# A change to a kernel

A Trainium2 kernel in raw Bass. Each change is traced through the code before it is run; then its result is given, and at the end why.

## The inputs

From the reference program:

~~~python
D_MODEL = 1024
BATCH = 1
SEQ = 256
DEPTH = 2
N_META = 16
N_EVEN = (DEPTH + 1) // 2
N_ODD = DEPTH // 2
EPS = 1e-5
D_SSD = D_MODEL // 2
SSD_HEADDIM = 64
SSD_HEADS = D_SSD // SSD_HEADDIM
SSD_GROUPS = 2
SSD_STATE = 128
SSD_CONV = 5
SSD_CHUNK = 128
SSD_CONV_DIM = D_SSD + 2 * SSD_GROUPS * SSD_STATE
D_DIFF = D_MODEL // 2
DIFF_HEADDIM = 64
DIFF_HEADS = D_DIFF // (2 * DIFF_HEADDIM)
ROPE_THETA = 500000.0
ROPE_DIM = DIFF_HEADDIM // 4
Q_BLOCK = 128
IN_AB = D_SSD + SSD_CONV_DIM + 2 * SSD_HEADS + 3 * D_DIFF
D_HYENA = D_MODEL
HYENA_SHORT = 3
HYENA_BANDS = 16
HYENA_EMB = 2 * HYENA_BANDS + 1
HYENA_FILTER_WIDTH = 64
HYENA_SHIFT = 0.05
HYENA_TARGET = 1e-2
HYENA_FAST_DECAY = 0.3
HYENA_SLOW_DECAY = 1.5
D_FF = 2816
N_EXPERTS = 8
TOP_K = 2
D_FF_EXPERT = 3584
kernel_name = 'hybrid_ssd_diffattn_hyena_moe_encoder'
F32 = jnp.float32
~~~

The reference program's inputs, by name, type and shape:

~~~text
x: float32 [1, 256, 1024]
meta_tokens: float32 [16, 1024]
norm_mix_even: float32 [1, 1024]
w_in_ab: float32 [1, 1024, 3088]
ssd_conv_w: float32 [1, 5, 1024]
ssd_conv_b: float32 [1, 1024]
ssd_a_log: float32 [1, 2, 8]
ssd_dt_bias: float32 [1, 2, 8]
ssd_d: float32 [1, 2, 8]
ssd_norm_w: float32 [1, 512]
diff_lambda: float32 [1, 4, 64]
diff_subln_w: float32 [1, 128]
w_out_ab: float32 [1, 1024, 1024]
norm_ffn_even: float32 [1, 1024]
ffn_w_gate: float32 [1, 1024, 2816]
ffn_w_up: float32 [1, 1024, 2816]
ffn_w_down: float32 [1, 2816, 1024]
norm_mix_odd: float32 [1, 1024]
hy_w_in: float32 [1, 1024, 3072]
hy_b_in: float32 [1, 3072]
hy_conv_w: float32 [1, 3, 3072]
hy_conv_b: float32 [1, 3072]
hy_f_w1: float32 [1, 33, 64]
hy_f_b1: float32 [1, 64]
hy_f_w2: float32 [1, 64, 64]
hy_f_b2: float32 [1, 64]
hy_f_w3: float32 [1, 64, 64]
hy_f_b3: float32 [1, 64]
hy_f_w4: float32 [1, 64, 2048]
hy_f_freq: float32 [1, 3, 64]
hy_skip: float32 [1, 1024]
hy_w_out: float32 [1, 1024, 1024]
hy_b_out: float32 [1, 1024]
norm_ffn_odd: float32 [1, 1024]
moe_router: float32 [1, 1024, 8]
moe_w_gate: float32 [1, 8, 1024, 3584]
moe_w_up: float32 [1, 8, 1024, 3584]
moe_w_down: float32 [1, 8, 3584, 1024]
final_norm: float32 [1024]
~~~

## The kernel

This version passes the check below. Parts that the changes do not touch are left out, as marked.

~~~python
from contextlib import ExitStack
import math
import numpy as np
# ... lines 4 to 9 stand in the diff
ACT = mybir.ActivationFunctionType
AX = mybir.AxisListType
P = 128
D = 1024
KT = D // P
SEQ = 256
META = 16
T = SEQ + META
# ... lines 18 to 22 left out
FF = 2816
FFT = FF // P
FEXP = 3584
NE = 8
HY = 3 * D
# ... lines 28 to 36 stand in the diff
ROUND = 12582912.0
C_NME, C_CW, C_CB, C_SNW, C_SUB, C_NFE, C_NMO, C_BIN, C_SKIP, C_BOUT, C_A = 0, 8, 48, 56, 60, 61, 69, 77, 101, 109, 117
# ... lines 39 to 45 stand in the diff
    K_AT[_name] = (_at, _n)
    _at += _n
K_ALL = _at
K_FIRST = K_AT["uf"][0]
def shape_constants():
    f32 = np.float32
    c = np.zeros((P, K_ALL), f32)
    def put(name, a):
        at, n = K_AT[name]
        c[:a.shape[0], at:at + n] = a.reshape(a.shape[0], n)
# ... lines 56 to 63 left out
    pos = np.arange(T, dtype=f32)
# ... lines 65 to 79 left out
    put("cf", tiles(np.cos(w).astype(f32)))
    put("sf", tiles(np.sin(w).astype(f32)))
    put("ci", tiles((np.cos(w[META:]).T / T).astype(f32)))
    put("si", tiles((np.sin(w[META:]).T / T).astype(f32)))
    us = (np.arange(SEQ)[:, None] < np.arange(SEQ)[None, :]).astype(f32)
# ... lines 85 to 92 stand in the diff
    ang = (f32(2.0 * math.pi) * pos / f32(T))[:, None] * bands[None, :]
    zpos = np.ascontiguousarray(np.concatenate([t[:, None], np.cos(ang), -np.sin(ang)], axis=-1).T.astype(f32))
    lo, hi = math.log(1e-2) / 1.5, math.log(1e-2) / 0.3
    deltas = np.abs(np.linspace(lo, hi, D, dtype=f32))
    window = (np.exp(-t[:, None] * deltas[None, :]) + f32(0.05)).astype(f32)
    return {"k_table": c, "k_sel8": sel8, "k_zpos": zpos, "k_window": np.ascontiguousarray(tiles(window))}
class Steps:
    def __init__(self, eng, chain):
        self.eng, self.chain, self.count, self.i, self.per = eng, chain, {}, None, {}
    def __call__(self, ins, sem=None):
        sem = self.chain if sem is None else sem
        ins.then_inc(sem, 1)
        n = self.count[id(sem)] = self.count.get(id(sem), 0) + 1
        self.eng.wait_ge(sem, n if self.i is None or id(sem) not in self.per else self.per[id(sem)] * self.i + n)
    def credit(self, sem, n):
        self.count[id(sem)] = self.count.get(id(sem), 0) + n
    def loop(self, i, per):
        self.i, self.per = i, {id(s): k for s, k in per}
        self.start = dict(self.count)
    def end(self, times):
        for s, k in self.per.items():
            assert self.count.get(s, 0) - self.start.get(s, 0) == k, (self.count.get(s, 0), self.start.get(s, 0), k)
            self.count[s] = self.start.get(s, 0) + k * times
        self.i = None
def tile_order():
    order = []
    def add(group, first, n=1):
        order.extend((group, k) for k in range(first, first + n))
# ... lines 121 to 158 left out
    add("vspec", 0, 12)
    add("inv", 0, 8)
    add("ho", 0, 8)
    add("ss4", 0)
# ... lines 163 to 169 stand in the diff
CREDIT = {"hy": 8, "gate": 4, "up": 4}
def trunk(nc, A, out):
    ctx = ExitStack()
    with ctx:
        sems = {}
        def sem(name):
            if name not in sems:
                sems[name] = ctx.enter_context(nc.semaphore(name))
            return sems[name]
        def sb(name, shape, dt=F32):
            return ctx.enter_context(nc.sbuf_tensor(name, shape, dt))
        ps = [ctx.enter_context(nc.psum_tensor(f"ps{i}", [P, 512], F32)) for i in range(8)]
        hT = sb("hT", [P, KT, T])
# ... lines 183 to 191 left out
        eps = sb("eps", [P, 1])
        bcast = sb("bcast", [P, 16 + 16 + 256 + 16 + 4])
        lam = sb("lam", [P, 8])
        wdt = sb("wdt", [P, KT, 16])
# ... lines 196 to 204 stand in the diff
            return a.rearrange("p (a b) -> p a b", a=dims[0]) if dims else a
# ... lines 206 to 212 stand in the diff
            n = a * (b or 1) * (c or 1)
            assert at + n <= arena_n, (at, n)
            v = arena[:, at:at + n]
            if c:
                return v.rearrange("p (a b c) -> p a b c", a=a, b=b)
            return v.rearrange("p (a b) -> p a b", a=a) if b else v
# ... lines 219 to 245 left out
        KR = area(0, 3, D)
        KI = area(3072, 3, D)
        kfb = area(6144, 3, 2 * D)
        KE = area(12288, 3, D)
        KO = area(15360, 3, D)
# ... lines 251 to 254 left out
        pad = area(12672, 8, T + 2)
        vtok = area(14864, 3, D)
        YR = area(17936, 3, D)
        YI = area(21008, 3, D)
# ... lines 259 to 279 stand in the diff
            return ps[n % 8]
        def used(group):
            return sem("used_" + group)
        block = ctx.enter_context(nc.Block())
# ... lines 284 to 317 left out
        slot_in = [sem(f"slot{i}_in") for i in range(RING)]
        def slot(n, k=KT):
            return ring[:, n % RING, 0:k * 256].rearrange("p (k n) -> p k n", k=k)
        moe = {n: A[n] for n in ("moe_w_gate", "moe_w_up", "moe_w_down")}
        @block.sync
        def _(sp):
            for n, (src, k) in enumerate(stream):
                if n >= RING:
                    sp.wait_ge(sem("tile_ready"), NUMBER[last_tile(n - RING)] + 1)
                if n == B_FF + 8:
                    sp.dma_start(win, A["k_window"]).then_inc(sem("window_in"), 16)
# ... lines 329 to 354 stand in the diff
            for tt in range(2):
                sp.wait_ge(sem("out_ready"), 2 * tt + 2)
                sp.dma_start(out[0, tt * P:(tt + 1) * P, :], osb2[:, tt, :]).then_inc(sem("out_done"), 16)
            sp.wait_ge(sem("out_done"), 32)
        @block.gpsimd
        def _(pool):
            g = Steps(pool, sem("pool_chain"))
            g(nc.gpsimd.memset(ones[:], 1.0), sem("pool_consts"))
            g(nc.gpsimd.memset(eps[:], EPS), sem("pool_consts"))
            g(nc.gpsimd.memset(zero16[:], 0.0), sem("pool_consts"))
# ... lines 365 to 372 left out
            for k in range(6):
# ... lines 374 to 376 left out
                g(nc.gpsimd.tensor_tensor(YR[0:n, k // 2, c], prod[0:n, 0, :], prod[0:n, 1, :], ALU.subtract), sem("spec_ready"))
                g(nc.gpsimd.tensor_tensor(YI[0:n, k // 2, c], prod[0:n, 2, :], prod[0:n, 3, :], ALU.add), sem("spec_ready"))
        @block.scalar
        def _(act):
            a = Steps(act, sem("act_chain"))
            act.dma_start(ktab[:, 0:K_FIRST], A["k_table"][:, 0:K_FIRST]).then_inc(sem("ident_in"), 16)
            act.dma_start(xtok, A["x"][0].rearrange("(t p) d -> p t d", p=P)).then_inc(sem("x_in"), 16)
            act.dma_start(mtok[0:META, :], A["meta_tokens"]).then_inc(sem("x_in"), 16)
# ... lines 385 to 402 left out
            for which, at, src in rows:
                act.dma_start(prow[at:at + src.shape[0], which, :], src).then_inc(sem("param_in"), 16)
# ... lines 405 to 412 left out
            act.dma_start(d_in, A["ssd_d"].rearrange("e a h -> e (a h)").partition_broadcast(P)).then_inc(sem("dt_in"), 16)
# ... lines 414 to 420 left out
            def copy(group, k, dst, part=P, cols=slice(0, T), scale=1.0):
                t = ready(act, group, k)
                a(nc.scalar.activation(dst, t[0:part, cols], ACT.Copy, scale=scale), used(group))
# ... lines 424 to 426 left out
            def square(lo, hi, toks=slice(0, T)):
                a(nc.scalar.activation(sq[:, lo:hi, toks], hT[:, lo:hi, toks], ACT.Square), sem("act_squares"))
# ... lines 429 to 550 left out
            a(nc.scalar.activation(kfb[0:META, 2, :], kfb[0:META, 2, :], ACT.Abs), sem("kabs_ready"))
            for k in range(12):
                ft, half = k // 4, k % 2
                n = TOKS[ft][1]
                dst = KR if k % 4 < 2 else KI
# ... lines 556 to 561 left out
            with act.Fori(0, 3) as i:
                a.loop(i, [(used("hy"), 8), (sem("tap0_ready"), 8)])
                for b in range(8):
# ... lines 565 to 570 left out
                    a(nc.scalar.activation(hyc[:, bass.ds(j, 1), :].rearrange("p a t -> p (a t)"), pad[:, b, 0:T], ACT.Identity,
                                           bias=par[:, bass.ds(j + C_HCB, 1)], scale=par[:, bass.ds(j + C_HCW, 1)]), sem("tap0_ready"))
                a.end(3)
            for k in range(6):
                tt, half = k // 2, k % 2
# ... lines 576 to 578 left out
            square(0, 4, slice(META, T))
            t = ready(act, "ss4", 0)
            a(nc.scalar.activation(rstd[:, 0:SEQ], t[:, 0:SEQ], ACT.Sqrt, bias=eps[:, 0:1], scale=1.0 / D), used("ss4"))
            act.wait_ge(sem("logit_shift"), 1)
# ... lines 583 to 614 stand in the diff
        def _(dve):
            v = Steps(dve, sem("dve_chain"))
            V = nc.vector
            def mult_add(out_, in0, scalar, in1, s=None, op0=ALU.mult, op1=ALU.add):
                v(V.scalar_tensor_tensor(out=out_, in0=in0, scalar=scalar, in1=in1, op0=op0, op1=op1), s)
# ... lines 620 to 628 left out
            V.memset(crd[:, 0:1], 0.0).then_inc(used("up"), CREDIT["up"])
            V.memset(crd[:, 1:2], 0.0).then_inc(sem("taps_ready"), 8)
# ... lines 631 to 638 left out
            v(V.tensor_reduce(lam[:, 1:2], lam_in[:, 128:192], AX.X, ALU.add), sem("lam_sums"))
# ... lines 640 to 643 left out
            for j in range(8):
# ... lines 645 to 650 left out
                for k in range(1, CONV):
                    mult_add(c, xp[:, j, k:k + T], w(k), c, sem("conv_ready") if k == CONV - 1 else None)
# ... lines 653 to 656 left out
            mult_add(dtw[:, 1, :], dtw[:, 0, :], -1.0, dtw[:, 0, :], sem("dt_raw"), ALU.mult, ALU.max)
            dve.wait_ge(sem("dt_log"), 1)
            mult_add(dtw[:, 4, :], dtw[:, 0, :], 0.0, dtw[:, 3, :], sem("dt_ready"), ALU.max, ALU.add)
            for tt in range(3):
                mult_add(dtw[:, 5, 16 * tt:16 * tt + 16], dtw[:, 4, 16 * tt:16 * tt + 16], -1.0, dtw[:, 7, 0:16], sem("a_vec_ready"), ALU.mult, ALU.mult)
# ... lines 662 to 666 left out
            for h in range(HEADS):
# ... lines 668 to 673 left out
                v(V.tensor_tensor(m[0:META, 2, :], m[0:META, 2, :], RB[0:META, h % 2, 2, :], ALU.add), sem("decay_sum"))
# ... lines 675 to 681 left out
                v(V.tensor_tensor(m[0:META, 2, :], m[0:META, 2, :], wt[0:META, 2, :], ALU.mult), sem("m_ready"))
# ... lines 683 to 691 left out
            for g in range(2):
                dve.wait_ge(used("gss"), g + 1)
                v(V.reciprocal(sq[:, 4 + g, :], sq[:, 4 + g, :]))
                for k in range(2 * g, 2 * g + 2):
                    mult_add(cat[:, k, :], ysb[:, k, :], par[:, C_SNW + k:C_SNW + k + 1], sq[:, 4 + g, :], sem("cat_ready"), ALU.mult, ALU.mult)
# ... lines 697 to 728 left out
            for k in range(4):
                dve.wait_ge(used("oss"), k + 1)
                v(V.reciprocal(sq[:, 4 + k, :], sq[:, 4 + k, :]))
                mult_add(cat[:, 4 + k, :], osb[:, k, :], lam[:, 5:6], sq[:, 4 + k, :], sem("cat_ready"), ALU.mult, ALU.mult)
# ... lines 733 to 738 left out
            V.memset(crd[:, 2:3], 0.0).then_inc(used("gate"), CREDIT["gate"])
# ... lines 740 to 755 left out
                v(V.tensor_tensor(hT[:, j, :], hT[:, j, :], t[:, 0:T], ALU.add), used("down"))
# ... lines 757 to 773 left out
            for pp, ts in ((P, slice(0, 2)), (META, slice(2, 3))):
                v(V.tensor_tensor(KE[0:pp, ts, :], kfb[0:pp, ts, 0:D], kfb[0:pp, ts, D:2 * D], ALU.add))
                v(V.tensor_tensor(KO[0:pp, ts, :], kfb[0:pp, ts, 0:D], kfb[0:pp, ts, D:2 * D], ALU.subtract), sem("keo_ready"))
            dve.wait_ge(sem("kabs_ready"), 1)
            for pp, ts in ((P, slice(0, 2)), (META, slice(2, 3))):
                v(V.tensor_tensor(kfb[0:pp, ts, 0:D], kfb[0:pp, ts, 0:D], kfb[0:pp, ts, D:2 * D], ALU.add), sem("kabs_sum"))
# ... lines 780 to 784 left out
            V.memset(crd[:, 4:5], 0.0).then_inc(used("hy"), CREDIT["hy"])
            v.credit(sem("taps_ready"), 8)
            with dve.Fori(0, 3) as i:
                v.loop(i, [(sem("taps_ready"), 8), (sem("dve_chain"), 8)])
                for b in range(8):
# ... lines 790 to 793 left out
                    mult_add(o, pad[:, b, 2:2 + T], par[:, bass.ds(j + C_HCW + 48, 1)], o, sem("taps_ready"))
                v.end(3)
            v(V.tensor_tensor(hyc[:, 8:16, :], hyc[:, 8:16, :], hyc[:, 0:8, :], ALU.mult), sem("v_ready"))
            for k in range(6):
                ft, half = k // 2, k % 2
# ... lines 799 to 807 left out
                v(V.tensor_tensor(prod[0:n, 2, :], KR[0:n, ft, c], ti[0:n, :], ALU.mult), sem("prod_ready"))
            for j in range(8):
                t = ready(dve, "inv", j)
                v(V.tensor_scalar(ytmp[:, 0, :], hyc[:, 8 + j, META:T], par[:, C_SKIP + j:C_SKIP + j + 1], None, ALU.mult))
# ... lines 812 to 827 stand in the diff
            for tt in range(2):
                l = lg[:, NE * tt:NE * tt + NE]
                l_f = l.rearrange("p (a f) -> p a f", a=1).to_broadcast([P, NE, NE])
                l_e = l.rearrange("p (e a) -> p e a", a=1).to_broadcast([P, NE, NE])
# ... lines 832 to 834 left out
                v(V.tensor_scalar(sh[:, NE * tt:NE * tt + NE], l, m1[:, tt:tt + 1], None, ALU.subtract), sem("logit_shift") if tt == 1 else None)
# ... lines 836 to 840 left out
            v(V.tensor_scalar(pick, rank, 1.5, None, ALU.is_lt), sem("pick_ready"))
            dve.wait_ge(sem("gate_exp"), 1)
            v(V.tensor_tensor(ex, ex, pick, ALU.mult))
            for tt in range(2):
# ... lines 845 to 917 stand in the diff
            f = Steps(dve, sem("final_chain"))
            f(V.reciprocal(rstd[:, 0:SEQ], rstd[:, 0:SEQ]))
            for k in range(KT):
                f(V.scalar_tensor_tensor(out=xn[:, k, 0:SEQ], in0=hT[:, k, META:T], scalar=par[:, C_FIN + k:C_FIN + k + 1],
                                         in1=rstd[:, 0:SEQ], op0=ALU.mult, op1=ALU.mult), sem("final_xn"))
            for k in range(4):
                dve.wait_ge(sem("final_turn"), k + 1)
                f(V.tensor_copy(osb2[:, k // 2, 512 * (k % 2):512 * (k % 2) + 512], ps[1 + k][:, :]), sem("out_ready"))
        @block.tensor
        def _(pe):
            def open_tile(group, k):
                n = NUMBER[(group, k)]
                if n >= 8:
                    g, j = ORDER[n - 8]
                    if g == "vspec":
                        pe.wait_ge(sem("prod_ready"), 2 * j + 2)
                    else:
                        pe.wait_ge(used(g), j + 1 + CREDIT.get(g, 0))
                return ps[n % 8]
            def close(ins):
                ins.then_inc(sem("tile_ready"), 1)
            def mm(o, l, r, start=True, stop=True):
                return nc.tensor.matmul(o, l, r, start=start, stop=stop)
            def turn(o, src, n=P):
                return nc.tensor.transpose(o, src, ident[0:n, 0:n])
            def arrived(n):
                pe.wait_ge(slot_in[n % RING], 16 * (n // RING + 1))
# ... lines 945 to 1056 left out
                    o = open_tile("at", 3 * h + kt)
# ... lines 1058 to 1100 left out
                        o2 = [open_tile("down", 2 * b + j) for j in range(2)]
# ... lines 1102 to 1122 left out
            for k in range(12):
                f0, nf = TOKS[k // 4]
                table, src = (CF, KE) if k % 4 < 2 else (SF, KO)
# ... lines 1126 to 1143 left out
            with pe.Fori(0, 3) as i:
                for b in range(4):
                    n = B_HY + b
                    pe.wait_ge(slot_in[n % RING], 16 * (n // RING + 1) + 16 * i)
# ... lines 1148 to 1162 left out
            for k in range(12):
                f0, nf = TOKS[k // 4]
                half = k // 2 % 2
# ... lines 1166 to 1195 left out
            o = open_tile("pos", 0)
            pick = rt[:, 64:80]
            for tt in range(2):
                for st in range(2):
                    mm(o[:, NE * tt:NE * tt + NE], US[:, st, P * tt:P * tt + P], pick[:, NE * st:NE * st + NE], st == 0, st == 1)
# ... lines 1201 to 1277 stand in the diff
            last.then_inc(sem("final_ss"), 1)
            pe.wait_ge(sem("final_xn"), KT)
            for k in range(4):
                for c in range(4):
# ... lines 1282 to 1303 left out
~~~

## The check

Each version is built for the chip and then run in the instruction-level simulator with its race detector on. The run must end, and the outputs must be finite and agree with the reference within bounds. A version can fail by a data race, a semaphore race, a deadlock, NaN or inf, wrong values, a read of memory that it has not written, or a refusal by the build. The simulator fills memory that was never written with NaN and refuses most reads of bytes that still belong to an earlier tile.

## Change 1, to the kernel above

~~~diff
--- before.py
+++ after.py
@@ -4,6 +4,7 @@
 import concourse.bass as bass
 from concourse import mybir
 F32 = mybir.dt.float32
+F32R = mybir.dt.float32r
 BF16 = mybir.dt.bfloat16
 I32 = mybir.dt.int32
 ALU = mybir.AluOpType
@@ -28,9 +29,10 @@
 SHORT = 3
 RING = 4
 SLOT = 11 * 256
-CAP = 96
+CAP = 128
 STAGES = FEXP // 256
-ITEMS = 2 * NE
+LATER = 2 * SEQ // (CAP + 1)
+ITEMS = NE + LATER
 LAMBDA_INIT = 0.8 - 0.6 * math.exp(-0.3 * 0)
 TWO_PI_A = 6.28125
 TWO_PI_B = 2.0 * math.pi - TWO_PI_A
@@ -39,7 +41,8 @@
 C_HCW, C_HCB, C_NFO, C_FIN, C_B = 128, 200, 224, 232, 240
 C_FV = 256
 K_SIZES = [("ident", P), ("perm", P), ("cos", T), ("sin", T), ("uf", 3 * T), ("ub", 3 * T), ("cf", 3 * T), ("sf", 3 * T),
-           ("ci", 3 * SEQ), ("si", 3 * SEQ), ("us", 2 * SEQ), ("iota", CAP), ("tri", NE * NE), ("cand", 2 * ITEMS)]
+           ("ci", 3 * SEQ), ("si", 3 * SEQ), ("us", 2 * SEQ), ("iota", CAP), ("tri", NE * NE),
+           ("nth", LATER * NE), ("expert", LATER * NE)]
 K_AT = {}
 _at = 0
 for _name, _n in K_SIZES:
@@ -85,8 +88,8 @@
     put("us", us.reshape(2, P, SEQ).transpose(1, 0, 2))
     put("iota", np.tile(np.arange(CAP, dtype=f32), (P, 1)))
     put("tri", np.tile((np.arange(NE)[:, None] > np.arange(NE)[None, :]).astype(f32).reshape(1, -1), (P, 1)))
-    cand = np.stack([np.tile(np.arange(NE), 2), np.repeat([CAP, 2 * CAP], NE)]).astype(f32)
-    put("cand", np.tile(cand.reshape(1, -1), (P, 1)))
+    put("nth", np.tile(np.repeat(np.arange(LATER), NE).astype(f32), (P, 1)))
+    put("expert", np.tile(np.tile(np.arange(NE), LATER).astype(f32), (P, 1)))
     sel8 = np.repeat(np.eye(HEADS, dtype=f32), P, axis=1)
     t = pos / f32(T - 1)
     bands = np.linspace(1e-4, 15, 16, dtype=f32)
@@ -163,7 +166,6 @@
     add("logit", 0)
     add("xk", 0, 4)
     add("pos", 0)
-    add("gt", 0, 4)
     return order
 ORDER = tile_order()
 NUMBER = {key: n for n, key in enumerate(ORDER)}
@@ -196,9 +198,31 @@
         fw1 = sb("fw1", [33, 64])
         fw23 = sb("fw23", [64, 2, 64])
         router = sb("router", [P, KT, NE])
-        ring = sb("ring", [P, RING, SLOT])
+        crd = sb("crd", [P, 16])
+        zero16 = sb("zero16", [P, 512], BF16)
+        tabf = sb("tabf", [1, 16])
+        tab = sb("tab", [1, 16], I32)
         arena_n = 25344
-        arena = sb("arena", [P, arena_n])
+        with ExitStack() as early:
+            arena = early.enter_context(nc.sbuf_tensor("arena", [P, arena_n], F32))
+            ring = early.enter_context(nc.sbuf_tensor("ring", [P, RING, SLOT], F32))
+        with ExitStack() as early:
+            raw = early.enter_context(nc.sbuf_tensor("raw", [P, 2, 3, 2048], F32))
+        w_lo = sb("w_lo", [P, 2, 3, 2048], F32R)
+        w_hi = sb("w_hi", [P, 2, 3, 2048], F32R)
+        xg_hi = sb("xg_hi", [P, KT, CAP], F32R)
+        xg_lo = sb("xg_lo", [P, KT, CAP], F32R)
+        eh_hi = sb("eh_hi", [P, 2, 2, CAP], F32R)
+        eh_lo = sb("eh_lo", [P, 2, 2, CAP], F32R)
+        xtk = sb("xtk", [P, 2, D])
+        ye = sb("ye", [P, D])
+        esg = sb("esg", [P, 2, 256])
+        eh = sb("eh", [P, 2, 256])
+        SEL = sb("SEL", [P, 2, CAP])
+        SELG = sb("SELG", [P, 2, CAP])
+        GT = sb("GT", [P, SEQ])
+        rt = sb("rt", [P, 1024])
+        osb2 = sb("osb2", [P, 2, D])
         def const(name, *dims):
             at, n = K_AT[name]
             a = ktab[:, at:at + n]
@@ -206,7 +230,7 @@
         ident, perm, cosT, sinT = const("ident"), const("perm"), const("cos"), const("sin")
         UF, UB, CF, SF = (const(n, 3) for n in ("uf", "ub", "cf", "sf"))
         CI, SI, US = const("ci", 3), const("si", 3), const("us", 2)
-        iota, tri, cand = const("iota"), const("tri", NE), const("cand", 2)
+        iota, tri, nth, expert = const("iota"), const("tri", NE), const("nth", LATER), const("expert", LATER)
         dt_bias, a_log, lam_in = bcast[:, 0:16], bcast[:, 16:32], bcast[:, 32:288]
         d_in, dskip = bcast[:, 288:304], bcast[:, 304:308]
         def area(at, a, b=None, c=None):
@@ -259,21 +283,6 @@
         prod = area(12672, 4, 512)
         invn = area(24080, 8)
         ytmp = area(24088, 2, SEQ)
-        ering = area(0, 2, 3 * 2048)
-        SEL = area(12288, 2, ITEMS, CAP)
-        SELG = area(15360, 2, ITEMS, CAP)
-        GT = area(18432, ITEMS, SEQ)
-        xtk = ring[:, 0, 0:2048].rearrange("p (a b) -> p a b", a=2)
-        xg = ring[:, 1, 0:KT * CAP].rearrange("p (a b) -> p a b", a=KT)
-        ye = ring[:, 1, 1024:2048]
-        esg = ring[:, 2, 0:384].rearrange("p (a b) -> p a b", a=2)
-        eh = ring[:, 2, 384:768].rearrange("p (a b) -> p a b", a=2)
-        rt = ring[:, 2, 768:2816]
-        osb2 = ring[:, 3, 0:2048].rearrange("p (a b) -> p a b", a=2)
-        crd = sb("crd", [P, 16])
-        zero16 = sb("zero16", [P, 512], BF16)
-        tabf = sb("tabf", [1, 16])
-        tab = sb("tab", [1, 16], I32)
         def ready(eng, group, k):
             n = NUMBER[(group, k)]
             eng.wait_ge(sem("tile_ready"), n + 1)
@@ -329,26 +338,40 @@
                     sp.dma_start(fw4[0:64, :], A["hy_f_w4"][0]).then_inc(sem("window_in"), 16)
                 sp.dma_start(slot(n, k), src).then_inc(slot_in[n % RING], 16)
             sp.wait_ge(sem("hyena_done"), 1)
-            def item(i, e):
-                with sp.Fori(0, STAGES // 2) as q:
-                    for p in range(2):
-                        s = 14 * i + 2 * q + p
-                        g = ering[:, p, 0:2048].rearrange("p (k n) -> p k n", k=KT)
-                        u = ering[:, p, 2048:4096].rearrange("p (k n) -> p k n", k=KT)
-                        d = ering[:, p, 4096:6144].rearrange("p (k n) -> p k n", k=2)
-                        sp.wait_ge(sem("gu_done"), s + 1)
-                        for w, dst in (("moe_w_gate", g), ("moe_w_up", u)):
-                            src = moe[w][0, bass.ds(e, 1), :, bass.ds(512 * q + 256 * p, 256)]
-                            sp.dma_start(dst, src.rearrange("e (k p) n -> p (e k) n", p=P)).then_inc(sem(f"gu_in{p}"), 16)
-                        sp.wait_ge(sem("down_done"), s + 1)
-                        src = moe["moe_w_down"][0, bass.ds(e, 1), bass.ds(512 * q + 256 * p, 256), :]
-                        sp.dma_start(d, src.rearrange("e (k p) n -> p (e k) n", p=P)).then_inc(sem(f"d_in{p}"), 16)
-            with sp.Fori(0, NE) as i:
+            def load(part, i, e, q, p, wait):
+                if wait:
+                    sp.wait_ge(sem(f"{part}_used"), 14 * i + 2 * q + p - 1)
+                c = bass.ds(512 * q + 256 * p, 256)
+                name = {"g": "moe_w_gate", "u": "moe_w_up", "d": "moe_w_down"}[part]
+                src = moe[name][0, bass.ds(e, 1), c, :] if part == "d" else moe[name][0, bass.ds(e, 1), :, c]
+                at = "gud".index(part)
+                dst = raw[:, p, at, :].rearrange("p (k n) -> p k n", k=2 if part == "d" else KT)
+                sp.dma_start(dst, src.rearrange("e (k p) n -> p (e k) n", p=P)).then_inc(sem(f"{part}_in{p}"), 16)
+            def item(i, e, first=False):
+                for p in range(2):
+                    load("g", i, e, 0, p, not first)
+                    load("u", i, e, 0, p, not first)
+                load("d", i, e, 0, 0, not first)
+                load("g", i, e, 1, 0, True)
+                load("u", i, e, 1, 0, True)
+                load("d", i, e, 0, 1, not first)
+                load("g", i, e, 1, 1, True)
+                load("u", i, e, 1, 1, True)
+                load("d", i, e, 1, 0, True)
+                with sp.Fori(0, STAGES // 2 - 2) as q:
+                    load("g", i, e, q + 2, 0, True)
+                    load("u", i, e, q + 2, 0, True)
+                    load("d", i, e, q + 1, 1, True)
+                    load("g", i, e, q + 2, 1, True)
+                    load("u", i, e, q + 2, 1, True)
+                    load("d", i, e, q + 2, 0, True)
+                load("d", i, e, STAGES // 2 - 1, 1, True)
+            item(0, 0, True)
+            with sp.Fori(1, NE) as i:
                 item(i, i)
-            sp.wait_ge(sem("later_count"), 1)
-            more = sp.value_load(tab[0:1, 0:1], min_val=0, max_val=NE)
+            sp.wait_ge(sem("later_table"), 1)
+            more = sp.value_load(tab[0:1, 0:1], min_val=0, max_val=LATER)
             with sp.If(more > 0):
-                sp.wait_ge(sem("later_table"), 1)
                 with sp.Fori(0, more) as j:
                     e = sp.value_load(tab[0:1, bass.ds(j + 1, 1)], min_val=0, max_val=NE - 1)
                     item(j + NE, e)
@@ -583,32 +606,56 @@
             a(nc.scalar.activation(rt[:, 32:48], rt[:, 16:32], ACT.Exp), sem("gate_exp"))
             for k in range(4):
                 copy("xk", k, xtk[:, k // 2, 512 * (k % 2):512 * (k % 2) + 512], P, slice(0, 512))
-            for k in range(4):
-                copy("gt", k, GT[0:CAP, 2 * k:2 * k + 2, :].rearrange("p a b -> p (a b)"), CAP, slice(0, 512))
-            def item(i):
-                act.wait_ge(sem("gather_ready"), 2 * i + 2)
-                a(nc.scalar.activation(xg[:, 4:8, :].rearrange("p a b -> p (a b)"), ps[7][:, 0:4 * CAP], ACT.Copy), sem("xg_act"))
-                with act.Fori(0, STAGES // 2) as q:
+            def high(part, i, q, p):
+                act.wait_ge(sem(f"{part}_in{p}"), 16 * (7 * i + q + 1))
+                at = "gud".index(part)
+                nc.scalar.activation(w_hi[:, p, at, :], raw[:, p, at, :], ACT.Copy).then_inc(sem(f"{part}_high"), 1)
+            def silu(n, p):
+                act.wait_ge(sem("u_used"), n + 1)
+                nc.scalar.activation(esg[:, p, :], ps[p][:, 0:256], ACT.Silu).then_inc(sem("sg_ready"), 1)
+            def turned_high(n, p):
+                act.wait_ge(sem("turned"), n + 1)
+                nc.scalar.activation(eh_hi[:, p].rearrange("p a b -> p (a b)"), ps[2 + p][:, 0:256], ACT.Copy).then_inc(sem("eh_high"), 1)
+            def half_ye(i):
+                act.wait_ge(sem("ye_ready"), i)
+                nc.scalar.activation(ye[:, 512:1024], ps[5][:, :], ACT.Copy).then_inc(sem("ye_act"), 1)
+            def item(i, first=False):
+                high("g", i, 0, 0)
+                if not first:
+                    turned_high(14 * i - 1, 1)
+                high("u", i, 0, 0)
+                for half in range(2):
+                    act.wait_ge(sem("gather_ready"), 2 * i + half + 1)
+                    nc.scalar.activation(xg_hi[:, 4 * half:4 * half + 4, :].rearrange("p a b -> p (a b)"), ps[6 + half][:, :],
+                                         ACT.Copy).then_inc(sem("xg_high"), 1)
+                high("g", i, 0, 1)
+                if not first:
+                    half_ye(i)
+                high("u", i, 0, 1)
+                with act.Fori(0, STAGES // 2 - 1) as q:
                     for p in range(2):
-                        act.wait_ge(sem("gu_done"), 14 * i + 2 * q + p + 3)
-                        nc.scalar.activation(esg[:, p, :], ps[p][:, 0:2 * CAP], ACT.Silu).then_inc(sem("sg_ready"), 1)
-                act.wait_ge(sem("ye_ready"), i + 1)
-                a(nc.scalar.activation(ye[0:CAP, 512:1024], ps[5][0:CAP, :], ACT.Copy), sem("ye_act"))
-            with act.Fori(0, NE) as i:
-                a.loop(i, [(sem("xg_act"), 1), (sem("ye_act"), 1)])
+                        silu(14 * i + 2 * q + p, p)
+                        high("d", i, q, p)
+                        turned_high(14 * i + 2 * q + p, p)
+                        high("g", i, q + 1, p)
+                        high("u", i, q + 1, p)
+                silu(14 * i + 12, 0)
+                high("d", i, 6, 0)
+                turned_high(14 * i + 12, 0)
+                silu(14 * i + 13, 1)
+                high("d", i, 6, 1)
+                act.wait_ge(sem("gt_turned"), i + 1)
+                nc.scalar.activation(GT[:], ps[2][:, 256:512], ACT.Copy).then_inc(sem("gt_ready"), 1)
+            item(0, True)
+            with act.Fori(1, NE) as i:
                 item(i)
-                a.end(NE)
-            act.wait_ge(sem("later_count"), 1)
-            more = act.value_load(tab[0:1, 0:1], min_val=0, max_val=NE)
+            act.wait_ge(sem("later_table"), 1)
+            more = act.value_load(tab[0:1, 0:1], min_val=0, max_val=LATER)
             with act.If(more > 0):
-                for k in range(4):
-                    act.wait_ge(sem("later_gt"), k + 1)
-                    a(nc.scalar.activation(GT[0:CAP, NE + 2 * k:NE + 2 * k + 2, :].rearrange("p a b -> p (a b)"), ps[2 + k % 2][0:CAP, :],
-                                           ACT.Copy), sem("later_gt_used"))
                 with act.Fori(0, more) as j:
-                    a.loop(j, [(sem("xg_act"), 1), (sem("ye_act"), 1)])
                     item(j + NE)
-                    a.end(1)
+            turned_high(14 * more + (14 * NE - 1), 1)
+            half_ye(more + NE)
             act.wait_ge(sem("final_ss"), 1)
             a(nc.scalar.activation(rstd[:, 0:SEQ], ps[0][:, 0:SEQ], ACT.Sqrt, bias=eps[:, 0:1], scale=1.0 / D), sem("final_root"))
         @block.vector
@@ -812,16 +859,17 @@
                 mult_add(ytmp[:, 1, :], t[:, 0:SEQ], invn[:, j:j + 1], ytmp[:, 0, :], used("inv"))
                 v(V.tensor_tensor(xn[:, j, 0:SEQ], ytmp[:, 1, :], hyc[:, 16 + j, META:T], ALU.mult), sem("yh_ready"))
             v(V.memset(crd[:, 5:6], 0.0), sem("hyena_done"))
-            V.memset(crd[:, 6:7], 0.0).then_inc(sem("gu_done"), 2)
-            V.memset(crd[:, 7:8], 0.0).then_inc(sem("down_done"), 2)
             for j in range(8):
                 t = ready(dve, "ho", j)
                 mult_add(hT[:, j, META:T], t[:, 0:SEQ], par[:, C_BOUT + j:C_BOUT + j + 1], hT[:, j, META:T], used("ho"), ALU.add, ALU.add)
             square(4, 8, sem("dve_squares"), slice(META, T))
             norm("ss4", C_NFO, slice(META, T), sem("xn4_ready"))
             lg, sh, ex = rt[:, 0:16], rt[:, 16:32], rt[:, 32:48]
-            rank, pick, gatev, posm = rt[:, 48:64], rt[:, 64:80], rt[:, 80:96], rt[:, 96:112]
+            rank, pick = rt[:, 48:64], rt[:, 64:80]
             m1 = rt[:, 112:128]
+            NI = ITEMS + 1
+            place, gatev = rt[:, 384:384 + 2 * NI], rt[:, 416:416 + 2 * NI]
+            place3, gate3 = place.rearrange("p (t i) -> p t i", t=2), gatev.rearrange("p (t i) -> p t i", t=2)
             gt_, eq_ = rt[:, 128:256], rt[:, 256:384]
             t = ready(dve, "logit", 0)
             v(V.tensor_copy(lg, t[:, 0:16]), used("logit"))
@@ -845,73 +893,109 @@
                 e = slice(NE * tt, NE * tt + NE)
                 v(V.tensor_reduce(m1[:, 2 + tt:3 + tt], ex[:, e], AX.X, ALU.add))
                 v(V.reciprocal(m1[:, 4 + tt:5 + tt], m1[:, 2 + tt:3 + tt]))
-                v(V.tensor_scalar(gatev[:, e], ex[:, e], m1[:, 4 + tt:5 + tt], None, ALU.mult))
+                v(V.tensor_scalar(gatev[:, NI * tt:NI * tt + NE], ex[:, e], m1[:, 4 + tt:5 + tt], None, ALU.mult))
             t = ready(dve, "pos", 0)
-            mult_add(posm, t[:, 0:16], 1.0, pick, None, ALU.add, ALU.mult)
-            v(V.tensor_scalar(posm, posm, -1.0, None, ALU.add))
-            flag, fpos, ek = rt[:, 384:400], rt[:, 400:416], rt[:, 416:432]
-            v(V.tensor_scalar(flag[:, 0:8], t[:, 16:24], float(CAP) + 0.5, None, ALU.is_gt))
-            v(V.tensor_scalar(flag[:, 8:16], t[:, 16:24], 2.0 * CAP + 0.5, None, ALU.is_gt), used("pos"))
+            v(V.memset(place, -1.0))
+            mult_add(place3[:, :, 0:NE], t[:, 0:16].rearrange("p (t e) -> p t e", t=2), 1.0,
+                     pick.rearrange("p (t e) -> p t e", t=2), None, ALU.add, ALU.mult)
+            v(V.tensor_scalar(place3[:, :, 0:NE], place3[:, :, 0:NE], -1.0, None, ALU.add))
+            def column(table, tt, i):
+                return table[:, NI * tt + i:NI * tt + i + 1] if isinstance(i, int) else table[:, bass.ds(i + NI * tt, 1)]
+            def select(i):
+                for tt in range(2):
+                    V.tensor_scalar(SEL[:, tt, :], iota, column(place, tt, i), None, ALU.is_equal).then_inc(sem("sel_ready"), 1)
+            select(0)
+            flag, nth_at, hit, prod3, place2 = (rt[:, a:a + n] for a, n in ((448, 8), (456, 8), (464, 24), (488, 24), (512, 16)))
+            hit3, prod3 = hit.rearrange("p (k e) -> p k e", k=LATER), prod3.rearrange("p (k e) -> p k e", k=LATER)
+            def over_k(a):
+                return a.rearrange("p (k e) -> p k e", k=1).to_broadcast([P, LATER, NE])
+            v(V.tensor_scalar(flag, t[:, 16:24], float(CAP) + 0.5, None, ALU.is_gt), used("pos"))
             v(V.tensor_reduce(tabf[0:1, 0:1], flag[0:1, :], AX.X, ALU.add))
-            v(V.tensor_copy(tab[0:1, 0:1], tabf[0:1, 0:1]), sem("later_count"))
-            for e in range(NE):
+            v(V.tensor_tensor_scan(nth_at, flag, flag, 0.0, ALU.add, ALU.bypass))
+            v(V.tensor_tensor(nth_at, nth_at, flag, ALU.subtract))
+            v(V.tensor_tensor(hit3, over_k(nth_at), nth, ALU.is_equal))
+            v(V.tensor_tensor(hit3, hit3, over_k(flag), ALU.mult))
+            v(V.tensor_tensor(prod3, hit3, expert, ALU.mult))
+            v(V.tensor_reduce(tabf[0:1, 1:1 + LATER], prod3[0:1], AX.X, ALU.add))
+            v(V.tensor_copy(tab[0:1, 0:1 + LATER], tabf[0:1, 0:1 + LATER]), sem("later_table"))
+            v(V.tensor_scalar(place2.rearrange("p (t e) -> p t e", t=2), place3[:, :, 0:NE], -float(CAP), None, ALU.add))
+            for tt in range(2):
+                v(V.tensor_tensor(prod3, hit3, over_k(place2[:, NE * tt:NE * tt + NE]), ALU.mult))
+                v(V.tensor_reduce(place3[:, tt, NE:ITEMS], prod3, AX.X, ALU.add))
+                v(V.tensor_tensor(prod3, hit3, over_k(gatev[:, NI * tt:NI * tt + NE]), ALU.mult))
+                v(V.tensor_reduce(gate3[:, tt, NE:ITEMS], prod3, AX.X, ALU.add))
+            def low(part, i, q, p):
+                dve.wait_ge(sem(f"{part}_high"), 14 * i + 2 * q + p + 1)
+                at = "gud".index(part)
+                V.tensor_tensor(w_lo[:, p, at, :], raw[:, p, at, :], w_hi[:, p, at, :].bitcast(F32), ALU.subtract).then_inc(sem(f"{part}_split"), 1)
+            def hidden(n, p):
+                dve.wait_ge(sem("sg_ready"), n + 1)
+                V.tensor_tensor(eh[:, p, :], esg[:, p, :], ps[p][:, 256:512], ALU.mult).then_inc(sem("h_ready"), 1)
+            def turned_low(n, p):
+                dve.wait_ge(sem("eh_high"), n + 1)
+                V.tensor_tensor(eh_lo[:, p].rearrange("p a b -> p (a b)"), ps[2 + p][:, 0:256],
+                                eh_hi[:, p].rearrange("p a b -> p (a b)").bitcast(F32), ALU.subtract).then_inc(sem("eh_split"), 1)
+            def half_ye(i):
+                dve.wait_ge(sem("ye_ready"), i)
+                V.tensor_copy(ye[:, 0:512], ps[4][:, :]).then_inc(sem("ye_dve"), 1)
+            def add_result(i, c):
+                dve.wait_ge(sem("comb_ready"), 4 * i - 4 + c + 1)
+                V.tensor_tensor(hT[:, 2 * c:2 * c + 2, META:T], hT[:, 2 * c:2 * c + 2, META:T],
+                                ps[6 + c % 2][:, :].rearrange("p (a b) -> p a b", a=2), ALU.add).then_inc(sem("comb_used"), 1)
+            def stage(i, q, p, ahead=True, turn_too=True):
+                low("d", i, q, p)
+                if turn_too:
+                    turned_low(14 * i + 2 * q + p, p)
+                if ahead:
+                    low("g", i, q + 1, p)
+                    low("u", i, q + 1, p)
+            def item(i, first=False):
+                low("g", i, 0, 0)
+                if not first:
+                    turned_low(14 * i - 1, 1)
+                low("u", i, 0, 0)
+                for half in range(2):
+                    dve.wait_ge(sem("xg_high"), 2 * i + half + 1)
+                    k = slice(4 * half, 4 * half + 4)
+                    V.tensor_tensor(xg_lo[:, k, :].rearrange("p a b -> p (a b)"), ps[6 + half][:, :],
+                                    xg_hi[:, k, :].rearrange("p a b -> p (a b)").bitcast(F32), ALU.subtract).then_inc(sem("xg_split"), 1)
+                low("g", i, 0, 1)
+                if not first:
+                    half_ye(i)
+                low("u", i, 0, 1)
+                hidden(14 * i, 0)
+                if not first:
+                    add_result(i, 0)
+                    add_result(i, 1)
+                stage(i, 0, 0)
+                hidden(14 * i + 1, 1)
+                if not first:
+                    add_result(i, 2)
+                    add_result(i, 3)
                 for tt in range(2):
-                    c = NE * tt + e
-                    v(V.tensor_scalar(SELG[:, tt, e, :], iota, posm[:, c:c + 1], gatev[:, c:c + 1], ALU.is_equal, ALU.mult), sem("selg_ready"))
-            for e in range(NE):
-                for tt in range(2):
-                    c = NE * tt + e
-                    v(V.tensor_scalar(SEL[:, tt, e, :], iota, posm[:, c:c + 1], None, ALU.is_equal), sem("sel_ready"))
-            V.memset(crd[:, 8:9], 0.0).then_inc(sem("comb_used"), 4)
-            v.credit(sem("comb_used"), 4)
-            def item(i):
-                dve.wait_ge(sem("gather_ready"), 2 * i + 1)
-                V.tensor_copy(xg[:, 0:4, :].rearrange("p a b -> p (a b)"), ps[6][:, 0:4 * CAP]).then_inc(sem("xg_dve"), 1)
-                with dve.Fori(0, STAGES // 2) as q:
+                    V.tensor_scalar(SELG[:, tt, :], iota, column(place, tt, i), column(gatev, tt, i), ALU.is_equal, ALU.mult).then_inc(sem("selg_ready"), 1)
+                select(i + 1)
+                stage(i, 0, 1)
+                with dve.Fori(0, STAGES // 2 - 2) as q:
                     for p in range(2):
-                        dve.wait_ge(sem("sg_ready"), 14 * i + 2 * q + p + 1)
-                        V.tensor_tensor(eh[:, p, :], esg[:, p, :], ps[p][:, 2 * CAP:4 * CAP], ALU.mult).then_inc(sem("h_ready"), 1)
-                dve.wait_ge(sem("ye_ready"), i + 1)
-                v(V.tensor_copy(ye[0:CAP, 0:512], ps[4][0:CAP, :]), sem("ye_dve"))
-                for c, bank in enumerate((6, 7, 2, 3)):
-                    dve.wait_ge(sem("comb_ready"), 4 * i + c + 1)
-                    v(V.tensor_tensor(hT[:, 2 * c:2 * c + 2, META:T], hT[:, 2 * c:2 * c + 2, META:T],
-                                      ps[bank][:, :].rearrange("p (a b) -> p a b", a=2), ALU.add), sem("comb_used"))
-            per = [(sem("ye_dve"), 1), (sem("comb_used"), 4)]
-            with dve.Fori(0, NE) as i:
-                v.loop(i, per)
+                        hidden(14 * i + 2 * q + 2 + p, p)
+                        stage(i, q + 1, p)
+                hidden(14 * i + 12, 0)
+                stage(i, 6, 0, ahead=False)
+                hidden(14 * i + 13, 1)
+                stage(i, 6, 1, ahead=False, turn_too=False)
+            item(0, True)
+            with dve.Fori(1, NE) as i:
                 item(i)
-                v.end(NE)
-            more = dve.value_load(tab[0:1, 0:1], min_val=0, max_val=NE)
+            more = dve.value_load(tab[0:1, 0:1], min_val=0, max_val=LATER)
             with dve.If(more > 0):
-                u = Steps(dve, sem("later_chain"))
-                scan = rt[:, 432:448]
-                u(V.tensor_tensor_scan(fpos, flag, flag, 0.0, ALU.add, ALU.bypass))
-                u(V.tensor_tensor(fpos, fpos, flag, ALU.subtract))
-                for k in range(NE):
-                    u(V.scalar_tensor_tensor(out=scan, in0=fpos, scalar=float(k), in1=flag, op0=ALU.is_equal, op1=ALU.mult))
-                    u(V.tensor_tensor(ek, scan, cand[:, 0, :], ALU.mult))
-                    u(V.tensor_reduce(tabf[0:1, 1 + k:2 + k], ek[0:1, :], AX.X, ALU.add))
-                    for tt in range(2):
-                        for half in range(2):
-                            e = slice(NE * half, NE * half + NE)
-                            src = slice(NE * tt, NE * tt + NE)
-                            u(V.tensor_tensor(ek[:, e], posm[:, src], cand[:, 1, e], ALU.subtract))
-                        u(V.tensor_tensor(ek, ek, scan, ALU.mult))
-                        u(V.tensor_reduce(m1[:, 8:9], ek, AX.X, ALU.add))
-                        for half in range(2):
-                            e = slice(NE * half, NE * half + NE)
-                            src = slice(NE * tt, NE * tt + NE)
-                            u(V.tensor_tensor(ek[:, e], gatev[:, src], scan[:, e], ALU.mult))
-                        u(V.tensor_reduce(m1[:, 9:10], ek, AX.X, ALU.add))
-                        u(V.tensor_scalar(SEL[:, tt, NE + k, :], iota, m1[:, 8:9], None, ALU.is_equal))
-                        u(V.tensor_scalar(SELG[:, tt, NE + k, :], iota, m1[:, 8:9], m1[:, 9:10], ALU.is_equal, ALU.mult), sem("later_sel"))
-                u(V.tensor_copy(tab[0:1, 1:1 + NE], tabf[0:1, 1:1 + NE]), sem("later_table"))
                 with dve.Fori(0, more) as j:
-                    v.loop(j, per)
                     item(j + NE)
-                    v.end(1)
-            dve.wait_ge(sem("comb_used"), 4 * more + 4 + 4 * NE)
+            turned_low(14 * more + (14 * NE - 1), 1)
+            half_ye(more + NE)
+            for c in range(4):
+                add_result(more + NE, c)
+            dve.wait_ge(sem("comb_used"), 4 * more + 4 * NE)
             V.tensor_tensor(sq[:, :, 0:SEQ], hT[:, :, META:T], hT[:, :, META:T], ALU.mult).then_inc(sem("final_squares"), 1)
             dve.wait_ge(sem("final_root"), 1)
             dve.wait_ge(sem("final_squares"), 1)
@@ -1201,77 +1285,97 @@
             for st in range(2):
                 last = mm(o[:, 16:24], ones[:], pick[:, NE * st:NE * st + NE], st == 0, st == 1)
             close(last)
-            for k in range(4):
-                o = open_tile("gt", k)
-                pe.wait_ge(sem("selg_ready"), 4 * k + 4)
-                for e in range(2):
-                    for tt in range(2):
-                        last = turn(o[0:CAP, SEQ * e + P * tt:SEQ * e + P * tt + P], SELG[:, tt, 2 * k + e, :])
-                close(last)
-            def item(i):
-                pe.wait_ge(sem("comb_used"), 4 * i + 2)
+            def product(o, hi, lo, w, start, stop):
+                mm(o, hi, w[0], start, False)
+                mm(o, hi, w[1], False, False)
+                return mm(o, lo, w[0], False, stop)
+            def columns(part, n, p):
+                pe.wait_ge(sem(f"{part}_split"), n + 1)
+                at = "gud".index(part)
+                w = [a[:, p, at, :].rearrange("p (k n) -> p k n", k=KT) for a in (w_hi, w_lo)]
+                for k in range(KT):
+                    last = product(ps[p][:, 256 * at:256 * at + 256], xg_hi[:, k, :], xg_lo[:, k, :], [a[:, k, :] for a in w], k == 0, k == KT - 1)
+                last.then_inc(sem(f"{part}_used"), 1)
+            def turn_hidden(n, p):
+                pe.wait_ge(sem("h_ready"), n + 1)
+                for j in range(2):
+                    last = turn(ps[2 + p][:, P * j:P * j + P], eh[:, p, P * j:P * j + P])
+                last.then_inc(sem("turned"), 1)
+            def down(n, p, end=False):
+                pe.wait_ge(sem("d_split"), n + 1)
+                pe.wait_ge(sem("eh_split"), n + 1)
+                w = [a[:, p, 2, :].rearrange("p (k n) -> p k n", k=2) for a in (w_hi, w_lo)]
+                for half in range(2):
+                    for j in range(2):
+                        last = product(ps[4 + half][:, :], eh_hi[:, p, j, :], eh_lo[:, p, j, :],
+                                       [a[:, j, 512 * half:512 * half + 512] for a in w], False, end and j == 1)
+                last.then_inc(sem("ye_ready" if end else "d_used"), 1)
+            def add_result(i, c):
+                if c >= 2:
+                    pe.wait_ge(sem("comb_used"), 4 * i - 4 + c - 1)
+                for d in range(2):
+                    last = mm(ps[6 + c % 2][:, SEQ * d:SEQ * d + SEQ], ye[:, P * (2 * c + d):P * (2 * c + d) + P], GT[:])
+                last.then_inc(sem("comb_ready"), 1)
+            def item(i, first=False):
+                if not first:
+                    turn_hidden(14 * i - 1, 1)
+                    pe.wait_ge(sem("comb_used"), 4 * i - 4)
+                pe.wait_ge(sem("sel_ready"), 2 * i + 2)
                 for d in range(KT):
                     for tt in range(2):
-                        last = mm(ps[6 + d // 4][:, CAP * (d % 4):CAP * (d % 4) + CAP], xtk[:, tt, P * d:P * d + P],
-                                  SEL[:, tt, bass.ds(i, 1), :].rearrange("p a c -> p (a c)"), tt == 0, tt == 1)
+                        last = mm(ps[6 + d // 4][:, CAP * (d % 4):CAP * (d % 4) + CAP], xtk[:, tt, P * d:P * d + P], SEL[:, tt, :], tt == 0, tt == 1)
                     if d % 4 == 3:
                         last.then_inc(sem("gather_ready"), 1)
-                pe.wait_ge(sem("xg_dve"), i + 1)
-                pe.wait_ge(sem("xg_act"), i + 1)
+                if not first:
+                    down(14 * i - 1, 1, end=True)
+                pe.wait_ge(sem("xg_split"), 2 * i + 2)
+                columns("g", 14 * i, 0)
+                columns("u", 14 * i, 0)
+                if not first:
+                    pe.wait_ge(sem("ye_dve"), i)
+                    pe.wait_ge(sem("ye_act"), i)
+                    pe.wait_ge(sem("gt_ready"), i)
+                    add_result(i, 0)
+                    add_result(i, 1)
+                columns("g", 14 * i + 1, 1)
+                turn_hidden(14 * i, 0)
+                columns("u", 14 * i + 1, 1)
+                if not first:
+                    add_result(i, 2)
+                    add_result(i, 3)
                 for bank in (4, 5):
-                    nc.tensor.matmul(ps[bank][0:CAP, :], zero16[:, 0:CAP], zero16[:], start=True, stop=False)
-                with pe.Fori(0, STAGES // 2) as q:
+                    nc.tensor.matmul(ps[bank][:, :], zero16[:, 0:CAP], zero16[:], start=True, stop=False)
+                down(14 * i, 0)
+                with pe.Fori(0, STAGES // 2 - 1) as q:
                     for p in range(2):
-                        pe.wait_ge(sem(f"gu_in{p}"), 32 * (7 * i + q + 1))
-                        for part in range(2):
-                            w = ering[:, p, 2048 * part:2048 * part + 2048].rearrange("p (k n) -> p k n", k=KT)
-                            for j in range(2):
-                                c = CAP * (2 * part + j)
-                                for k in range(KT):
-                                    last = mm(ps[p][:, c:c + CAP], w[:, k, P * j:P * j + P], xg[:, k, :], k == 0, k == KT - 1)
-                        last.then_inc(sem("gu_done"), 1)
-                    for p in range(2):
-                        pe.wait_ge(sem(f"d_in{p}"), 16 * (7 * i + q + 1))
-                        pe.wait_ge(sem("h_ready"), 14 * i + 2 * q + p + 1)
-                        w = ering[:, p, 4096:6144].rearrange("p (k n) -> p k n", k=2)
-                        for j in range(2):
-                            for half in range(2):
-                                last = nc.tensor.matmul(ps[4 + half][0:CAP, :], eh[:, p, CAP * j:CAP * j + CAP],
-                                                        w[:, j, 512 * half:512 * half + 512], start=False, stop=False)
-                        last.then_inc(sem("down_done"), 1)
-                for bank in (4, 5):
-                    last = nc.tensor.matmul(ps[bank][0:CAP, :], zero16[:, 0:CAP], zero16[:], start=False, stop=True)
-                last.then_inc(sem("ye_ready"), 1)
-                pe.wait_ge(sem("ye_dve"), i + 1)
-                pe.wait_ge(sem("ye_act"), i + 1)
-                pe.wait_ge(sem("comb_used"), 4 * i + 4)
-                for c, bank in enumerate((6, 7, 2, 3)):
-                    for d in range(2):
-                        last = mm(ps[bank][:, SEQ * d:SEQ * d + SEQ], ye[0:CAP, P * (2 * c + d):P * (2 * c + d) + P],
-                                  GT[0:CAP, bass.ds(i, 1), :].rearrange("p a t -> p (a t)"))
-                    last.then_inc(sem("comb_ready"), 1)
+                        n = 14 * i + 2 * q + 2 + p
+                        columns("g", n, p)
+                        turn_hidden(n - 1, 1 - p)
+                        columns("u", n, p)
+                        down(n - 1, 1 - p)
+                pe.wait_ge(sem("selg_ready"), 2 * i + 2)
+                for tt in range(2):
+                    last = turn(ps[2][:, SEQ + P * tt:SEQ + P * tt + P], SELG[:, tt, :])
+                last.then_inc(sem("gt_turned"), 1)
             pe.wait_ge(used("logit"), 1)
             pe.wait_ge(used("pos"), 1)
             pe.wait_ge(used("xk"), 4)
-            pe.wait_ge(used("gt"), 4)
-            pe.wait_ge(sem("sel_ready"), 2 * NE)
-            with pe.Fori(0, NE) as i:
+            item(0, True)
+            with pe.Fori(1, NE) as i:
                 item(i)
-            pe.wait_ge(sem("later_count"), 1)
-            more = pe.value_load(tab[0:1, 0:1], min_val=0, max_val=NE)
+            pe.wait_ge(sem("later_table"), 1)
+            more = pe.value_load(tab[0:1, 0:1], min_val=0, max_val=LATER)
             with pe.If(more > 0):
-                pe.wait_ge(sem("comb_used"), 4 * NE + 4)
-                for k in range(4):
-                    pe.wait_ge(sem("later_sel"), 4 * k + 4)
-                    if k >= 2:
-                        pe.wait_ge(sem("later_gt_used"), k - 1)
-                    for e in range(2):
-                        for tt in range(2):
-                            last = turn(ps[2 + k % 2][0:CAP, SEQ * e + P * tt:SEQ * e + P * tt + P], SELG[:, tt, NE + 2 * k + e, :])
-                    last.then_inc(sem("later_gt"), 1)
-                pe.wait_ge(sem("later_gt_used"), 4)
                 with pe.Fori(0, more) as j:
                     item(j + NE)
+            turn_hidden(14 * more + (14 * NE - 1), 1)
+            down(14 * more + (14 * NE - 1), 1, end=True)
+            i = more + NE
+            pe.wait_ge(sem("ye_dve"), i)
+            pe.wait_ge(sem("ye_act"), i)
+            pe.wait_ge(sem("gt_ready"), i)
+            for c in range(4):
+                add_result(i, c)
             pe.wait_ge(sem("final_squares"), 1)
             for k in range(KT):
                 last = mm(ps[0][:, 0:SEQ], ones[:], sq[:, k, 0:SEQ], k == 0, k == KT - 1)
~~~

### Trace

1. Hunks in order.
- Constants: `CAP` 96 to 128; `LATER = 512 // 129 = 3`; `ITEMS = 11`; F32R added; table `cand` becomes `nth` and `expert`; tile group `gt` removed.
- Allocation: `arena` and `ring` are released, `raw` is allocated and released, then `w_lo`, `w_hi` and the rest are allocated. `crd`, `zero16`, `tabf` and `tab` move ahead.
- SP: `load` has waits on `g_used`, `u_used`, `d_used` and increments on `g_in*`, `u_in*`, `d_in*`.
- ACT: hi copies, silu, turned hi, half of `ye`, `GT`.
- DVE: routing table, `select`, lo splits, hidden, additions into `hT`.
- PE: three-product F32R matmuls, banks 0/1 for gate and up, 2/3 for transposes, 4/5 for down, 6/7 for gather and combine.

2. Space. In floats from the arena base: `arena` 0..25344, `ring` ..36608. New: `w_lo` 0..12288, `w_hi` ..24576, `xg_hi`/`xg_lo` ..26624, `eh_hi`/`eh_lo` ..27648, `xtk` ..29696, `ye` ..30720, `esg`/`eh` ..31744, `SEL`/`SELG`/`GT` ..32512, `rt` ..33536, `osb2` ..35584. The new set fits inside the old span. `ktab` grows by 32 + 48 - 32 = 48 floats, 192 bytes. The full total cannot be formed from printed lines, and the growth is small.

3. Does `raw` sharing bytes with `w_lo` lose data? `low` writes `w_lo[:, p, at, :]` from `raw[:, p, at, :]` minus `w_hi`, the same elements in place, after `{part}_high`. The next load of these bytes waits on `{part}_used`, which PE raises after reading both halves. The overlay is consistent.

4. Do old arena contents get overwritten early? SP waits `hyena_done`, raised after all `inv` work on DVE. `w_hi` is written only after `g_in0`, which follows it. `xg_hi` covers the tail of `ytmp` (24088..24600), whose last reader also precedes `hyena_done`. `rt`, `xtk` and `SEL` lie in ring slots, and they are written after the logit, xk and pos tiles, behind the `ho` matmuls. Closed as far as printed.

5. Routing columns. `NI = 12`, so `place` is 384..408, `gatev` 416..440, `flag` 448, `nth_at` 456, `hit` 464..488, `prod3` 488..512, `place2` 512..528, inside 1024 with no overlap. The last `select(i + 1)` has i = 10 at most and reads column 11, which holds -1 from the memset. At most three experts exceed 128 of 512 picks. Closed.

6. Gate and up banks. `columns("g", n, p)` rewrites `ps[p]`, read last by `silu(n-2)` and `hidden(n-2)`. PE ran `turn_hidden(n-2)` one stage earlier, and it waited `h_ready >= n-1`. Across items, `turn_hidden(14 * i - 1, 1)` heads the item. The u group's start flag clears bits of the whole bank, but the g group is already complete, and the Trainium skill's PSUM page says only bits are cleared, not data. Closed.

7. Bank 2 also holds the `GT` transpose in 256:512. Before it, PE ran `down(14i+12, 0)`, which waited `eh_split >= 14i+13`, so ACT and DVE have left bank 2. The next write there is `turn_hidden(14(i+1), 0)`, after PE has waited for `gt_ready >= i+1`. No collision.

8. Banks 6 and 7. Item i starts with `comb_used >= 4i-4`. Additions made inside items 1..i-1 total exactly that. Item 0's gather was read before PE passed `xg_split >= 2`. In `add_result`, c = 2 waits 4i-3 and c = 3 waits 4i-2, releasing bank 6 and then bank 7. Banks 4 and 5 are reopened with the zero matmul only after `ye_dve >= i` and `ye_act >= i`. Closed.

9. `SEL` is overwritten by `select(i+1)` after DVE passed `xg_high >= 2i+2`, which follows both `gather_ready` increments; `sel_ready` is then 2(i+1). `SELG` in item i follows the same gather, so it follows PE's transpose of item i-1. Both hold.

10. Slot reuse for g and u. Stage n = 14i+2q+p reuses the half of n-2. The wait `14 * i + 2 * q + p - 1` is n-1, and `columns` increments `{part}_used` once for every stage. Stages 0..n-2 make n-1. Exact.

11. Is the same formula right for d? `down` ends with `last.then_inc(sem("ye_ready" if end else "d_used"), 1)`. Calls without `end` in one item: `down(14 * i, 0)`, and in the loop of six trips by two, `down(n - 1, 1 - p)` for n = 14i+2..14i+13, that is stages 14i+1..14i+12. That is 13 per item. Stage 14i+13 runs at the next item's head with `end=True` and increments `ye_ready` only. So `d_used` advances 13 per 14 stages, while the load formula counts 14.

12. Item 0: first loads skip the wait. Load d stage 2 waits `d_used >= 1`, met by down(0). Load d stage 13 waits 12, met by stages 0..11. Passes.

13. Item 1: load d stage 14 waits 13, met by stages 0..12. Load d stage 15 waits 14; stage 13 adds nothing, so down(14) must provide it. down(14) needs d stage 14, g/u stages 14 and 15 and `eh_split` 15, all loaded earlier in SP's order. It proceeds, later than necessary. Load d stage 16 waits 15, provided by down(15), whose data is already loaded. Load d stage 27 waits 26: 13 from item 0 plus stages 14..26. Item 1 finishes its loads.

14. Item 2: SP issues g and u of stages 28 and 29, then `load("d", 2, e, 0, 0, True)` waits `d_used >= 14*2 - 1 = 27`. The increments possible before down(28) are stages 0..12 and 14..26, 26 in all. down(27) goes to `ye_ready`. The 27th increment would be down(28).

15. down(28) waits `d_split >= 29`. DVE's `low("d", 2, 0, 0)` waits `d_high` 29, and ACT's `high("d", 2, 0, 0)` waits `d_in0 >= 16*(7*2+0+1) = 240`. `d_in0` then holds 14 loads, 224. The fifteenth is the one SP is holding back. The cycle closes: SP on PE, PE on DVE, DVE on ACT, ACT on SP.

16. Could another line add to `d_used`? The diff's DVE, ACT and PE blocks contain no other increment of it, and the removed credits were for `gu_done` and `down_done`. The omitted parts are unchanged code, and the replaced version used `down_done` for this purpose. The loop `sp.Fori(1, NE)` always reaches i = 2, whatever the routing.

17. Weighing. Banks, split buffers and the selection tables close. Using released allocations leaves a small residual doubt at build. The certain fault on every schedule is the `d_used` count, short by one per item, which tightens in item 1 and becomes unsatisfiable at stage 28. No earlier race was found. The forecast is a deadlock.

Verdict before the run: it deadlocks (chance of passing: 3 in 100).

### Result

The version deadlocked.

~~~text
DeadlockException: Deadlock detected!
simulate(): machine quiescent with 9 timeline(s) still parked — deadlock:
  Core 0: SP waits for PE, PE waits for DVE, DVE waits for ACT, ACT waits for SP.
  The program has branches, so an instruction said to be still to come may never run.
  Core 0: SP is stuck at I-268 (DMACopy, kernel.py:349): d_used (Sem115) is 26 and must be >= 27. PE I-5969 (Matmult, kernel.py:1024) adds 1 on each pass of its loop, and PE is stuck in that loop at I-5957; 5 more instructions would add to it.
  Core 0: PE is stuck at I-5957 (EventSemaphore, just before kernel.py:1024): d_split (Sem223) is 28 and must be >= 29. DVE I-3558 (TensorTensor, kernel.py:930) adds 1 on each pass of its loop, and DVE is stuck in that loop at I-3558; 11 more instructions would add to it.
  Core 0: DVE is stuck at I-3558 (TensorTensor, kernel.py:930): d_high (Sem186) is 28 and must be >= 29. ACT I-1785 (Activation, kernel.py:612) adds 1 on each pass of its loop, and ACT is stuck in that loop at I-1785; 7 more instructions would add to it.
  Core 0: ACT is stuck at I-1785 (Activation, kernel.py:612): d_in0 (Sem111) is 224 and must be >= 240. SP I-268 (DMACopy, kernel.py:349) adds 16 on each pass of its loop, and SP is stuck in that loop at I-268; 5 more instructi
~~~

## Trying a fix

Step 11 found this fault: `d_used` counts 13 of 14 stages, so SP's wait for 27 meets 26. The PE, DVE and ACT waits (28, 28, 224) are step 15's cycle. A repair can count `end=True` stages too; `ye` readers can then wait for 14 counts per item.

~~~diff
--- before.py
+++ after.py
@@ -618,5 +618,5 @@
                 nc.scalar.activation(eh_hi[:, p].rearrange("p a b -> p (a b)"), ps[2 + p][:, 0:256], ACT.Copy).then_inc(sem("eh_high"), 1)
             def half_ye(i):
-                act.wait_ge(sem("ye_ready"), i)
+                act.wait_ge(sem("d_used"), 14 * i)
                 nc.scalar.activation(ye[:, 512:1024], ps[5][:, :], ACT.Copy).then_inc(sem("ye_act"), 1)
             def item(i, first=False):
@@ -937,5 +937,5 @@
                                 eh_hi[:, p].rearrange("p a b -> p (a b)").bitcast(F32), ALU.subtract).then_inc(sem("eh_split"), 1)
             def half_ye(i):
-                dve.wait_ge(sem("ye_ready"), i)
+                dve.wait_ge(sem("d_used"), 14 * i)
                 V.tensor_copy(ye[:, 0:512], ps[4][:, :]).then_inc(sem("ye_dve"), 1)
             def add_result(i, c):
@@ -1310,5 +1310,5 @@
                         last = product(ps[4 + half][:, :], eh_hi[:, p, j, :], eh_lo[:, p, j, :],
                                        [a[:, j, 512 * half:512 * half + 512] for a in w], False, end and j == 1)
-                last.then_inc(sem("ye_ready" if end else "d_used"), 1)
+                last.then_inc(sem("d_used"), 1)
             def add_result(i, c):
                 if c >= 2:
~~~

Every stage now adds one to `d_used`, so SP's 27 is met by `down(26)`, and 14 * i marks the finished sum in banks 4 and 5. The next increment follows PE's waits on `ye_dve` and `ye_act`, so neither new wait can be overtaken. The tail has not run: there PE rewrites bank 6 without its own `comb_used` wait and leans on DVE's order. Later items and values are also untested, but two items ran cleanly. Chance of passing: 77 in 100.

The patched version passed the check.

The pass confirms that one count per stage on `d_used` frees the load of stage 28 and that both new waits hold in this simulation; the patched version was not run on a chip. It cures the fault and gives up nothing of the split or the overlap. The run does not tell whether the branch for `more > 0` was taken. The three hunks were run only together. PE's tail still has no `comb_used` wait before bank 6, nor before bank 7; its wait on `ye_dve` stands in, because DVE raises that count after the additions it makes inside the last item.

## Why change 1 failed

The deciding rule is counter arithmetic in the code: the stride in a wait must equal what one item adds, and no wait may need an increment that lies behind it. Before the change, PE's loop of `STAGES // 2` trips by two raised `down_done` on all 14 stages of an item, and `ye_ready` had a closing matmul of its own. The cycle depends on no checker convention, so a chip would hang too (not run); the Trainium skill's "Debugging Trainium Hangs" names unsatisfiable semaphore waits as a usual cause.

The trace in hindsight. Steps 11, 14 and 15 decided it, and the message confirmed them. Step 9 is false where it says "`sel_ready` is then 2(i+1)": select(0) through select(i+1) make 2(i+2) = 2i+4 increments, which is what item i+1 waits for, so its conclusion stands. Step 16 is incomplete where it says the removed credits were for `gu_done` and `down_done`: the credit of 4 on `comb_used` was removed as well, though none of the three touches `d_used`. Step 8 leaves out the tail, where PE writes banks 6 and 7 without the wait that heads an item. Step 4 closed only as far as the printed lines allow, and step 2 left the full total open. The deadlocked version reached the simulator, which settles the build doubt. The patched version keeps the same overlays, banks and selection tables, so no fault in them showed in the check.

To carry over. When a pipelined stage's last trip is peeled into the next item and increments a different semaphore, recount the increments per item against the stride in every wait on the original one, and carry the count through later items until the shortfall exceeds the slack in the waits (here the third item), because a small shortfall may at first only delay.
